# Issue order of the first feature pair's up-projection weight differences in the gate/up phase of `Ffn`

A Trainium2 kernel in Tile, reviewed for correctness before it was run.

## The reference

~~~python
import math
import jax, jax.numpy as jnp
from jax import lax
import numpy as np
D_MODEL = 1024
BATCH = 1
SEQ = 1024
DEPTH = 1
DEC_BATCH = 8
DEC_SEQ = 8
PAST_LEN = 2048
PAGE_SIZE = 128
N_META = 16
D_FF = 2816
DN_DK = 128
DN_DV = 128
DN_HEADS = D_MODEL // DN_DV
DN_CONV = 4
DN_CHUNK = 64
SWA_HD = 128
SWA_HEADS = D_MODEL // SWA_HD
SWA_KV_HEADS = SWA_HEADS // 4
SWA_GROUP = SWA_HEADS // SWA_KV_HEADS
WINDOW = 128
SWA_BLOCK = 128
RMS_EPS = 1e-6
L2_EPS = 1e-6
DN_QK_W = DN_HEADS * DN_DK
DN_V_W = DN_HEADS * DN_DV
DN_CONV_W = 2 * DN_QK_W + DN_V_W
SWA_Q_W = SWA_HEADS * SWA_HD
SWA_KV_W = SWA_KV_HEADS * SWA_HD
IN_SIZES = (DN_CONV_W, DN_V_W, DN_HEADS, DN_HEADS, SWA_Q_W, SWA_KV_W, SWA_KV_W, D_MODEL, D_MODEL)
D_IN = sum(IN_SIZES)
kernel_name = 'hybrid_gdn_swa_macaron_step'
def rms_norm(x, g):
    xf = x.astype(jnp.float32)
    y = xf * lax.rsqrt(jnp.mean(xf * xf, axis=-1, keepdims=True) + RMS_EPS)
    return (y * g.astype(jnp.float32)).astype(x.dtype)
def l2_normalize(x):
    return x * lax.rsqrt(jnp.sum(x * x, axis=-1, keepdims=True) + L2_EPS)
def swiglu(x, w_gate, w_up, w_down):
    return (jax.nn.silu(x @ w_gate) * (x @ w_up)) @ w_down
def half_ffn(h, g_pre, g_post, w_gate, w_up, w_down):
    return h + 0.5 * rms_norm(swiglu(rms_norm(h, g_pre), w_gate, w_up, w_down), g_post)
def causal_conv(xp, w):
    k_w = w.shape[0]
    t = xp.shape[1] - (k_w - 1)
    out = xp[:, 0:t] * w[0]
    for j in range(1, k_w):
        out = out + xp[:, j:j + t] * w[j]
    return out
def alibi_slopes():
    return jnp.exp2(-8.0 * jnp.arange(1, SWA_HEADS + 1, dtype=jnp.float32) / SWA_HEADS)
def gated_delta_chunked(q, k, v, beta, g):
    n, t, h, dk = q.shape
    dv = v.shape[-1]
    c = DN_CHUNK
    nz = t // c
    def blocks(x):
        return jnp.moveaxis(x.reshape((n, nz, c) + x.shape[2:]), 2, 3)
    q, k, v, beta, g = (blocks(x) for x in (q, k, v, beta, g))
    gc = jnp.cumsum(g, axis=-1)
    causal = jnp.tril(jnp.ones((c, c), bool))
    strict = jnp.tril(jnp.ones((c, c), bool), -1)
    diff = gc[..., :, None] - gc[..., None, :]
    decay = jnp.where(causal, jnp.exp(jnp.where(causal, diff, 0.0)), 0.0)
    kk = jnp.einsum('nzhid,nzhjd->nzhij', k, k)
    a_mat = jnp.where(strict, beta[..., :, None] * kk * decay, 0.0) + jnp.eye(c, dtype=q.dtype)
    rhs = jnp.concatenate([v * beta[..., None], k * (beta * jnp.exp(gc))[..., None]], axis=-1)
    sol = lax.linalg.triangular_solve(a_mat, rhs, left_side=True, lower=True, unit_diagonal=True)
    u_base, w = sol[..., :dv], sol[..., dv:]
    qk = jnp.einsum('nzhid,nzhjd->nzhij', q, k) * decay
    q_dec = q * jnp.exp(gc)[..., None]
    k_dec = k * jnp.exp(gc[..., -1:] - gc)[..., None]
    c_dec = jnp.exp(gc[..., -1])
    def step(s, xs):
        u_b, w_c, qk_c, qd_c, kd_c, cd_c = xs
        u = u_b - jnp.einsum('nhcd,nhde->nhce', w_c, s)
        o = jnp.einsum('nhcd,nhde->nhce', qd_c, s) + jnp.einsum('nhij,nhje->nhie', qk_c, u)
        s = s * cd_c[..., None, None] + jnp.einsum('nhcd,nhce->nhde', kd_c, u)
        return s, o
    xs = tuple(jnp.moveaxis(x, 1, 0) for x in (u_base, w, qk, q_dec, k_dec, c_dec))
    s0 = jnp.zeros((n, h, dk, dv), jnp.float32)
    s, o = lax.scan(step, s0, xs)
    o = jnp.transpose(o, (1, 0, 3, 2, 4)).reshape(n, t, h, dv)
    return o, s
def gated_delta_prompt(q, k, v, beta, g):
    pad = (-q.shape[1]) % DN_CHUNK
    def padf(x):
        return jnp.pad(x, ((0, 0), (pad, 0)) + ((0, 0),) * (x.ndim - 2))
    o, s = gated_delta_chunked(padf(q), padf(k), padf(v), padf(beta), padf(g))
    return o[:, pad:], s
def gated_delta_recurrent(q, k, v, beta, g, s0):
    def step(s, xs):
        q_t, k_t, v_t, b_t, g_t = xs
        s = s * jnp.exp(g_t)[..., None, None]
        u = b_t[..., None] * (v_t - jnp.einsum('nhd,nhde->nhe', k_t, s))
        s = s + k_t[..., :, None] * u[..., None, :]
        return s, jnp.einsum('nhd,nhde->nhe', q_t, s)
    xs = tuple(jnp.moveaxis(x, 1, 0) for x in (q, k, v, beta, g))
    s, o = lax.scan(step, s0.astype(jnp.float32), xs)
    return jnp.moveaxis(o, 0, 1), s
def sink_softmax(scores, dist, mask, sinks, slopes):
    m = slopes.reshape(SWA_KV_HEADS, SWA_GROUP, 1, 1)
    logits = jnp.where(mask, scores - m * jnp.minimum(dist, WINDOW).astype(jnp.float32), -jnp.inf)
    sink = jnp.broadcast_to(sinks.astype(jnp.float32).reshape(SWA_KV_HEADS, SWA_GROUP, 1, 1), logits.shape[:-1] + (1,))
    return jax.nn.softmax(jnp.concatenate([logits, sink], axis=-1), axis=-1)[..., :-1]
def swa_banded(q, k, v, sinks, slopes, n_keep):
    n, t = q.shape[:2]
    pad = (-t) % SWA_BLOCK
    nb = (t + pad) // SWA_BLOCK
    def padf(x):
        return jnp.pad(x, ((0, 0), (pad, 0), (0, 0), (0, 0)))
    def band(x):
        xb = x.reshape(n, nb, SWA_BLOCK, SWA_KV_HEADS, SWA_HD)
        prev = jnp.concatenate([jnp.zeros_like(xb[:, :1]), xb[:, :-1]], axis=1)
        return jnp.concatenate([prev, xb], axis=2)
    qb = padf(q).reshape(n, nb, SWA_BLOCK, SWA_KV_HEADS, SWA_GROUP, SWA_HD).astype(jnp.float32)
    kb, vb = band(padf(k)), band(padf(v))
    k_meta, v_meta = k[:, :N_META], v[:, :N_META]
    pos = (jnp.arange(t + pad) - pad).reshape(nb, SWA_BLOCK)
    kpos = jnp.concatenate([pos - SWA_BLOCK, pos], axis=1)
    dist_meta = pos[:, :, None] - jnp.arange(N_META)[None, None, :]
    dist_band = pos[:, :, None] - kpos[:, None, :]
    dist = jnp.concatenate([dist_meta, dist_band], axis=-1)
    mask = jnp.concatenate([dist_meta >= 0,
                            (dist_band >= 0) & (dist_band <= WINDOW) & (kpos[:, None, :] >= N_META)], axis=-1)
    scale = SWA_HD ** -0.5
    scores = jnp.concatenate([
        jnp.einsum('nbqkgd,nskd->nbkgqs', qb, k_meta.astype(jnp.float32)),
        jnp.einsum('nbqkgd,nbskd->nbkgqs', qb, kb.astype(jnp.float32))], axis=-1) * scale
    p = sink_softmax(scores, dist[:, None, None], mask[:, None, None], sinks, slopes).astype(v.dtype)
    o = (jnp.einsum('nbkgqs,nskd->nbqkgd', p[..., :N_META], v_meta)
         + jnp.einsum('nbkgqs,nbskd->nbqkgd', p[..., N_META:], vb))
    o = o.reshape(n, t + pad, SWA_HEADS, SWA_HD)[:, pad:]
    return o, (k_meta, v_meta, k[:, -n_keep:], v[:, -n_keep:])
def swa_step(q, k, v, k_meta, v_meta, k_buf, v_buf, sinks, slopes):
    n, t = q.shape[:2]
    w = k_buf.shape[1]
    k_all = jnp.concatenate([k_buf.astype(k.dtype), k], axis=1)
    v_all = jnp.concatenate([v_buf.astype(v.dtype), v], axis=1)
    qg = q.reshape(n, t, SWA_KV_HEADS, SWA_GROUP, SWA_HD).astype(jnp.float32)
    qpos = PAST_LEN + jnp.arange(t)
    kpos = PAST_LEN - w + jnp.arange(w + t)
    dist_meta = qpos[:, None] - jnp.arange(N_META)[None, :]
    dist_band = qpos[:, None] - kpos[None, :]
    dist = jnp.concatenate([dist_meta, dist_band], axis=-1)
    mask = jnp.concatenate([dist_meta >= 0,
                            (dist_band >= 0) & (dist_band <= WINDOW) & (kpos[None, :] >= N_META)], axis=-1)
    scale = SWA_HD ** -0.5
    scores = jnp.concatenate([
        jnp.einsum('ntkgd,nskd->nkgts', qg, k_meta.astype(jnp.float32)),
        jnp.einsum('ntkgd,nskd->nkgts', qg, k_all.astype(jnp.float32))], axis=-1) * scale
    p = sink_softmax(scores, dist, mask, sinks, slopes).astype(v.dtype)
    o = (jnp.einsum('nkgts,nskd->ntkgd', p[..., :N_META], v_meta.astype(v.dtype))
         + jnp.einsum('nkgts,nskd->ntkgd', p[..., N_META:], v_all))
    return o.reshape(n, t, SWA_HEADS, SWA_HD), (k_all[:, -w:], v_all[:, -w:])
def token_mixer(u, conv_hist, w_in, conv_w, a_log, dt_bias, dn_norm_w, w_out, dn_core, swa_core):
    n, t, _ = u.shape
    f32 = jnp.float32
    split_at = np.cumsum(IN_SIZES)[:-1].tolist()
    qkv_pre, z, b, a, sq, sk, sv, g_dn, g_swa = jnp.split(u @ w_in, split_at, axis=-1)
    xp = jnp.concatenate([conv_hist.astype(u.dtype), qkv_pre], axis=1)
    new_conv = xp[:, -(DN_CONV - 1):]
    qkv = jax.nn.silu(causal_conv(xp, conv_w)).astype(f32)
    dq, dk, dv = jnp.split(qkv, [DN_QK_W, 2 * DN_QK_W], axis=-1)
    dq = l2_normalize(dq.reshape(n, t, DN_HEADS, DN_DK)) * (DN_DK ** -0.5)
    dk = l2_normalize(dk.reshape(n, t, DN_HEADS, DN_DK))
    dv = dv.reshape(n, t, DN_HEADS, DN_DV)
    beta = jax.nn.sigmoid(b.astype(f32))
    g = -jnp.exp(a_log.astype(f32)) * jax.nn.softplus(a.astype(f32) + dt_bias.astype(f32))
    o_dn, s_new = dn_core(dq, dk, dv, beta, g)
    o_dn = rms_norm(o_dn, dn_norm_w) * jax.nn.silu(z.astype(f32).reshape(n, t, DN_HEADS, DN_DV))
    o_dn = o_dn.reshape(n, t, DN_V_W).astype(u.dtype)
    o_sw, swa_states = swa_core(sq.reshape(n, t, SWA_HEADS, SWA_HD),
                                sk.reshape(n, t, SWA_KV_HEADS, SWA_HD),
                                sv.reshape(n, t, SWA_KV_HEADS, SWA_HD))
    o_sw = o_sw.reshape(n, t, SWA_Q_W)
    y = jax.nn.sigmoid(g_dn) * o_dn + jax.nn.sigmoid(g_swa) * o_sw
    return y @ w_out, (new_conv, s_new.astype(u.dtype)) + swa_states
def setup_inputs(seed: int = 0) -> dict:
    key = jax.random.key(seed)
    ks = jax.random.split(key, 40)
    f32 = jnp.float32
    cnt = [0]
    def nk():
        cnt[0] += 1
        return ks[cnt[0] - 1]
    def nrm(shape, scale):
        return jax.random.normal(nk(), shape, f32) * scale
    def gain(width):
        return 1.0 + 0.05 * jax.random.normal(nk(), (DEPTH, width), f32)
    n_keep = min(WINDOW, PAST_LEN)
    inp = {}
    inp['x_prompt'] = nrm((BATCH, SEQ, D_MODEL), 1.0)
    inp['x_sample'] = nrm((DEC_BATCH, DEC_SEQ, D_MODEL), 1.0)
    inp['state_dn_conv'] = nrm((DEPTH, DEC_BATCH, DN_CONV - 1, DN_CONV_W), 1.0)
    inp['state_dn_ssm'] = nrm((DEPTH, DEC_BATCH, DN_HEADS, DN_DK, DN_DV), 0.05)
    inp['cache_swa_meta_k'] = nrm((DEPTH, DEC_BATCH, N_META, SWA_KV_HEADS, SWA_HD), 1.0)
    inp['cache_swa_meta_v'] = nrm((DEPTH, DEC_BATCH, N_META, SWA_KV_HEADS, SWA_HD), 1.0)
    inp['cache_swa_k'] = nrm((DEPTH, DEC_BATCH, n_keep, SWA_KV_HEADS, SWA_HD), 1.0)
    inp['cache_swa_v'] = nrm((DEPTH, DEC_BATCH, n_keep, SWA_KV_HEADS, SWA_HD), 1.0)
    inp['meta_tokens'] = nrm((N_META, D_MODEL), 1.0)
    inp['ffn1_norm_pre'] = gain(D_MODEL)
    inp['ffn1_norm_post'] = gain(D_MODEL)
    inp['ffn1_w_gate'] = nrm((DEPTH, D_MODEL, D_FF), D_MODEL ** -0.5)
    inp['ffn1_w_up'] = nrm((DEPTH, D_MODEL, D_FF), D_MODEL ** -0.5)
    inp['ffn1_w_down'] = nrm((DEPTH, D_FF, D_MODEL), D_FF ** -0.5)
    inp['mix_norm_pre'] = gain(D_MODEL)
    inp['mix_norm_post'] = gain(D_MODEL)
    inp['w_in'] = nrm((DEPTH, D_MODEL, D_IN), D_MODEL ** -0.5)
    inp['dn_conv_w'] = nrm((DEPTH, DN_CONV, DN_CONV_W), DN_CONV ** -0.5)
    inp['dn_a_log'] = jnp.log(jax.random.uniform(nk(), (DEPTH, DN_HEADS), f32, 1.0, 16.0))
    dt = jnp.exp(jax.random.uniform(nk(), (DEPTH, DN_HEADS), f32, math.log(1e-3), math.log(1e-1)))
    inp['dn_dt_bias'] = dt + jnp.log(-jnp.expm1(-dt))
    inp['dn_norm_w'] = gain(DN_DV)
    inp['swa_sinks'] = nrm((DEPTH, SWA_HEADS), 0.5)
    inp['w_out'] = nrm((DEPTH, D_MODEL, D_MODEL), D_MODEL ** -0.5)
    inp['ffn2_norm_pre'] = gain(D_MODEL)
    inp['ffn2_norm_post'] = gain(D_MODEL)
    inp['ffn2_w_gate'] = nrm((DEPTH, D_MODEL, D_FF), D_MODEL ** -0.5)
    inp['ffn2_w_up'] = nrm((DEPTH, D_MODEL, D_FF), D_MODEL ** -0.5)
    inp['ffn2_w_down'] = nrm((DEPTH, D_FF, D_MODEL), D_FF ** -0.5)
    return inp
def reference(x_prompt, x_sample, state_dn_conv, state_dn_ssm, cache_swa_meta_k, cache_swa_meta_v,
              cache_swa_k, cache_swa_v, meta_tokens, ffn1_norm_pre, ffn1_norm_post, ffn1_w_gate,
              ffn1_w_up, ffn1_w_down, mix_norm_pre, mix_norm_post, w_in, dn_conv_w, dn_a_log,
              dn_dt_bias, dn_norm_w, swa_sinks, w_out, ffn2_norm_pre, ffn2_norm_post, ffn2_w_gate,
              ffn2_w_up, ffn2_w_down):
    slopes = alibi_slopes()
    n_keep = min(WINDOW, PAST_LEN)
    def run_layer(h, l, conv_hist, dn_core, swa_core):
        h = half_ffn(h, ffn1_norm_pre[l], ffn1_norm_post[l], ffn1_w_gate[l], ffn1_w_up[l], ffn1_w_down[l])
        y, st = token_mixer(rms_norm(h, mix_norm_pre[l]), conv_hist, w_in[l], dn_conv_w[l], dn_a_log[l],
                            dn_dt_bias[l], dn_norm_w[l], w_out[l], dn_core, swa_core)
        h = h + rms_norm(y, mix_norm_post[l])
        h = half_ffn(h, ffn2_norm_pre[l], ffn2_norm_post[l], ffn2_w_gate[l], ffn2_w_up[l], ffn2_w_down[l])
        return h, st
    n_p = x_prompt.shape[0]
    meta = jnp.broadcast_to(meta_tokens.astype(x_prompt.dtype)[None], (n_p, N_META, D_MODEL))
    hp = jnp.concatenate([meta, x_prompt], axis=1)
    hs = x_sample
    p_st, s_st = [], []
    for l in range(DEPTH):
        conv0 = jnp.zeros((n_p, DN_CONV - 1, DN_CONV_W), hp.dtype)
        hp, st = run_layer(hp, l, conv0, gated_delta_prompt,
                           lambda q, k, v, l=l: swa_banded(q, k, v, swa_sinks[l], slopes, n_keep))
        p_st.append(st)
        hs, st = run_layer(hs, l, state_dn_conv[l],
                           lambda q, k, v, b, g, l=l: gated_delta_recurrent(q, k, v, b, g, state_dn_ssm[l]),
                           lambda q, k, v, l=l: swa_step(q, k, v, cache_swa_meta_k[l], cache_swa_meta_v[l],
                                                         cache_swa_k[l], cache_swa_v[l], swa_sinks[l], slopes))
        s_st.append(st)
    p_conv, p_ssm, p_meta_k, p_meta_v, p_win_k, p_win_v = [jnp.stack(a) for a in zip(*p_st)]
    s_conv, s_ssm, s_win_k, s_win_v = [jnp.stack(a) for a in zip(*s_st)]
    y_prompt = hp[:, N_META:]
    return (y_prompt, hs, p_conv, p_ssm, p_meta_k, p_meta_v, p_win_k, p_win_v, s_conv, s_ssm, s_win_k, s_win_v)
_drawn_inputs = setup_inputs
def setup_inputs(seed=0):
    import zlib
    import numpy as np
    out = dict(_drawn_inputs(seed))
    spreads = {}
    factors = {'cache_swa_meta_k': 3.92,
     'cache_swa_meta_v': 3.094,
     'swa_sinks': 8.0,
     'ffn2_norm_post': 3.608}
    for name, (base, spread) in spreads.items():
        noise = np.random.default_rng([zlib.crc32(name.encode()), seed]).standard_normal(out[name].shape)
        drawn = base * np.exp(spread * noise) if base else spread * noise
        out[name] = __import__('jax').numpy.asarray(drawn.astype(out[name].dtype))
    for name, factor in factors.items():
        out[name] = (out[name] * factor).astype(out[name].dtype)
    return out
~~~

## The kernel before

This version deadlocked:

~~~text
DeadlockException: Deadlock detected!
Tile T_170_902 (needed by I-903, InstTensorTensor from kernel.py::174) is waiting for a slot of tag 'T' of pool 'T' (bufs=3); all of that tag's slots are held by T_153_820, T_166_894, T_167_896.
Tile raw_218_1304 (needed by I-1305, InstDMACopy from kernel.py::168) is waiting for a slot of tag 'raw' of pool 'raw' (bufs=8); all of that tag's slots are held by raw_149_789, raw_150_791, raw_163_888, raw_164_890, raw_194_1130, raw_195_1132, raw_196_1134, raw_197_1136.
If the tiles on a line above must be live at the same time, raise bufs= for their tag or give some of them another tag.
  line 1853, in kernel: with tile.TileContext(nc, schedule_with_timeline_sim=True) as tc:
~~~

Parts that the change does not touch are left out, as marked.

~~~python
import itertools
from contextlib import ExitStack
import numpy as np
import concourse.bass as bass
import concourse.tile as tile
from concourse import mybir
F32 = mybir.dt.float32
F32R = mybir.dt.float32r
BF16 = mybir.dt.bfloat16
AF = mybir.ActivationFunctionType
ALU = mybir.AluOpType
AX = mybir.AxisListType
PSUM = bass.MemoryType.PSUM
DRAM = bass.MemoryType.DRAM
P = 128
D = 1024
KD = D // P
DFF = 2816
NF = DFF // P
NTOK = 1104
EPS = 1e-6
TILES = [(t * 128, 128) for t in range(8)] + [(1024, 80)]
CHUNKS = [(0, 512), (512, 256), (768, 336)]
CW = 512
CHUNK_TILES = [(0, 1, 2, 3), (4, 5), (6, 7, 8)]
WHOLE = tuple((i, 0, n) for i, (_, n) in enumerate(CHUNKS))
PIECES = ((0, 0, 256), (0, 256, 256)) + WHOLE[1:]
WHERE = [(i, TILES[t][0] - CHUNKS[i][0]) for i in range(3) for t in CHUNK_TILES[i]]
def f32(ap):
    return ap.bitcast(F32)
class Ctx:
# ... lines 32 to 37 left out
    def pool(self, es, name, bufs=1, space=None, side="left"):
        kw = {"bufs": bufs}
        if space is not DRAM:
            kw["side"] = side
        if space is not None:
            kw["space"] = space
        if space is not DRAM:
            kw["reuse_waits"] = "tile"
        return es.enter_context(self.tc.tile_pool(name=name, **kw))
    def t(self, pool, shape, dt=F32, tag=None, bufs=None):
        kw = {} if bufs is None else {"bufs": bufs}
        return pool.tile(shape, dt, tag=tag, name=self.name(tag), **kw)
# ... lines 50 to 84 left out
            c.nc.scalar.copy(hi, ps[:, k:k + 4])
            c.nc.vector.tensor_tensor(out=lo, in0=ps[:, k:k + 4], in1=f32(hi), op=ALU.subtract)
    return evac
def mm3_steps(nc, ps, w, x, k_range, first=True, last=True):
    n = len(k_range)
    for i, (wh, wl, xh, xl) in enumerate((*w(k), *x(k)) for k in k_range):
        nc.tensor.matmul(ps, wh, xh, start=first and i == 0, stop=False)
        yield
        nc.tensor.matmul(ps, wh, xl, start=False, stop=False)
        yield
        nc.tensor.matmul(ps, wl, xh, start=False, stop=last and i == n - 1)
        yield
def mm3(*args):
    drain(mm3_steps(*args))
def drain(steps):
    for _ in steps:
        pass
def weave(*streams):
    order = sorted((a + (b - a) * (i + 0.5) / n, j) for j, (g, a, b, n) in enumerate(streams) for i in range(n))
    for _, j in order:
        next(streams[j][0], None)
    for g, *_ in streams:
        drain(g)
def chained(*gens):
    for g in gens:
        yield from g
def steps_of(g, n):
    return itertools.islice(g, n)
def new_chunk(c, pool, i):
    return tuple(c.t(pool, [P, KD, CHUNKS[i][1]], F32R, tag=f"x{x}{i}") for x in "hl")
FAST = ((0, 0), (0, 1), (1, 0))
class Ffn:
    def __init__(self, c, names, I, ntok, h_d, plain):
        self.c, self.nc, self.h_d, self.plain = c, c.nc, h_d, plain
        wg, wu, wd = (I[n] for n in names)
        self.src = {"g": wg, "u": wu, "d": wd}
        self.order = (plain[0], *(f for f in range(NF // 2) if f not in plain), plain[1])
        self.half = ntok // 2
        self.tail = self.half - 512
        self.parts = ((0, 256), (256, self.half))
        self.rows = [P] * 8 + [2 * self.tail]
        self.X = {p: [None, None] for p in range(1, 8)}
        self.st, self.ready, self.early, self.fin, self.late = {}, {}, {}, {}, iter(())
    def x_tiles(self, pool, p, parts):
        for i in parts:
            lo, hi = self.parts[i]
            self.X[p][i] = tuple(self.c.t(pool, [P, 4, hi - lo], F32R, tag=f"x{p}{i}{x}") for x in "hl")
    def place(self, psum, p, i, o, src, n):
        c, nc = self.c, self.nc
        ps = c.t(psum, [P, 4, P], tag="tr")
        for k in range(4):
            nc.tensor.transpose(ps[:, k, :n], src[:n, k * P:(k + 1) * P], c.ident[:n, :n])
        hi, lo = (x[:, :, o:o + n] for x in self.X[p][i])
        nc.scalar.copy(hi, ps[:, :, :n])
        nc.vector.tensor_tensor(out=lo, in0=ps[:, :, :n], in1=f32(hi), op=ALU.subtract)
    def where(self, t):
        return (1, 256, self.tail) if t == 8 else (t % 4 // 2, t % 2 * P, P)
    def left(self, psum, x, t):
        i, o, n = self.where(t)
        for p, h in ((1, 0), (2, 512)):
            self.place(psum, p, i, o, x[:, h:h + 512], n)
            yield
    def right(self, pool, psum, x, y, t):
        nc = self.nc
        i, o, n = self.where(t)
        x1, x2, y1, y2 = x[:n, 0:512], x[:n, 512:], y[:n, 0:512], y[:n, 512:]
        s = self.c.t(pool, [P, 512], tag="sum", bufs=2)[:n]
        op = lambda e, out, a, b, o: e.tensor_tensor(out=out, in0=a, in1=b, op=o)
        op(nc.vector, s, y1, y2, ALU.add)
        op(nc.vector, y1, x1, y1, ALU.subtract)
        op(nc.gpsimd, x1, s, x1, ALU.subtract)
        op(nc.gpsimd, x2, x2, x1, ALU.subtract)
        for p, src in ((4, y2), (5, s), (7, y1), (6, x1), (3, x2)):
            self.place(psum, p, i, o, src, n)
            yield
    def raw(self, kind, fs, names, pin=lambda op: op):
        b = [{} for _ in fs]
        for name in names:
            r, s = int(name[0]) - 1, int(name[1]) - 1
            if kind == "d":
                r, s = s, r
            for x, f in zip(b, fs):
                x[name] = self.c.t(self.rawp, [P, 512], tag="raw")
                pin(self.nc.sync.dma_start(x[name].rearrange("p (k t) -> p k t", t=P),
                                           self.src[kind][f + s * (NF // 2)][:, 4 * r:4 * r + 4]))
        return b
    def difference(self, b, name, x, y, pin=lambda op: op):
        if name not in b:
            b[name] = self.c.t(self.tp, [P, 512], tag="T")
            pin(self.nc.vector.tensor_tensor(out=b[name], in0=b[x], in1=b[y], op=ALU.subtract))
        return b[name]
    def w_op(self, b, p, key=None):
        if key in self.ready:
            return self.ready.pop(key)
        c, nc, made = self.c, self.nc, lambda *a: self.difference(b, *a)
        if p == 4:
            made("T1", "12", "11")
            s = made("T2", "22", "T1")
            nc.vector.tensor_tensor(out=s, in0=b["21"], in1=s, op=ALU.subtract)
        elif p == 7:
            s = made("T3", "22", "12")
        elif p == 5:
            s = made("T1", "12", "11")
        elif p == 6:
            made("T1", "12", "11")
            s = made("T2", "22", "T1")
        else:
            s = b[{1: "11", 2: "21", 3: "22"}[p]]
        return self.w_split(self.wp, s)
    def w_split(self, pool, s):
        hi, lo = (self.c.t(pool, [P, 512], F32R, tag=f"w{x}") for x in "hl")
        self.nc.scalar.copy(hi, s)
        self.nc.gpsimd.tensor_tensor(out=lo, in0=s, in1=f32(hi), op=ALU.subtract)
        return hi, lo
    def ahead(self, pool, tag):
        for kind in "gu":
            r = f32(self.c.t(pool, [P, KD, P], F32R, tag=tag))
            self.nc.sync.dma_start(r, self.src[kind][self.order[0]])
            r = r.rearrange("p k t -> p (k t)")
            for p, name in ((1, "11"), (2, "21")):
                b = {name: r[:, 512 * (p - 1):512 * p]}
                self.ready[self.order[0], kind, p] = self.w_op(b, p)
    def sixth_ahead(self):
        b, = self.raw("g", self.order[:1], ("11", "12", "22"), self.c.tc.keep_in_program_order)
        t = self.c.t(self.rawp, [P, 512], tag="raw")
        for out, x, y in ((t, b["12"], b["11"]), (b["22"], b["22"], t)):
            self.nc.vector.tensor_tensor(out=out, in0=x, in1=y, op=ALU.subtract)
        self.ready[self.order[0], "g", 6] = self.w_split(self.wp, b["22"])
    def view(self, ps, parts):
        return ps[:, 256 + self.parts[parts[0]][0]:256 + self.parts[parts[-1]][1]]
    def cols(self, a, parts):
        return a[:, self.parts[parts[0]][0]:self.parts[parts[-1]][1]]
    def product(self, ps, w, p, parts, first):
        for k in range(4):
            for a, b in FAST:
                for i in parts:
                    self.nc.tensor.matmul(self.view(ps, (i,)), w[a][:, k * P:(k + 1) * P], self.X[p][i][b][:, k, :],
                                          start=first and k + a + b == 0, stop=k == 3 and a == 1, skip_group_check=not first)
                yield
    def v(self, tag):
        return self.c.t(self.vp[tag], [P, self.half], tag=tag)
    def gate_up(self, f, kind, prods, b, parts=(0, 1), a_bank="A"):
        nc = self.nc
        st = self.st.setdefault((f, kind), {})
        for p in prods:
            w = self.w_op(b, p, (f, kind, p)) if (p, "w") not in st else st[p, "w"]
            if len(parts) == 1:
                st[p, "w"] = w
            bank = {1: a_bank, 2: a_bank, 6: "B", 7: "B", 4: "B", 5: "C", 3: "C"}[p]
            first = p not in (2, 3)
            if bank == "B" or first and bank not in st:
                st[bank] = self.c.t(self.pb[bank], [P, 1024], tag=bank)
            yield from self.product(st[bank], w, p, parts, first)
            ps, sl = self.view(st[bank], parts), lambda a: self.cols(a, parts)
            if p == 1:
                if "s" not in st:
                    st["s"] = self.v("s" + kind)
                nc.scalar.copy(sl(st["s"]), ps)
            elif p == 2:
                if kind == "g":
                    if f not in self.h11:
                        self.h11[f] = self.v("g11")
                    nc.scalar.activation(sl(self.h11[f]), ps, AF.Silu)
                else:
                    h = sl(self.h11[f])
                    nc.vector.tensor_tensor(out=h, in0=h, in1=ps, op=ALU.mult)
            else:
                out, x = {6: ("u2", "s"), 7: ("s", "u2"), 4: ("s", "s"), 3: ("u2", "u2"), 5: (None, None)}[p]
                if out:
                    if out not in st:
                        st[out] = self.v(out + kind)
                    nc.vector.tensor_tensor(out=st[out], in0=st[x], in1=ps, op=ALU.add)
                if p == 7:
                    st["u3"] = self.v("u3" + kind)
                    st["third"] = nc.vector.tensor_tensor(out=st["u3"], in0=st["s"], in1=self.view(st["C"], parts),
                                                          op=ALU.add).ins
            if len(parts) == 2 and p != 6:
                next(self.late, None)
    def hidden(self, f):
        c, nc = self.c, self.nc
        g, u = self.st[f, "g"], self.st[f, "u"]
        op = lambda out, x, y, o: nc.vector.tensor_tensor(out=out, in0=x, in1=y, op=o)
        stores = []
        def times(key):
            (nc.vector if f == self.order[-1] and key != "u3" else nc.gpsimd).tensor_tensor(out=g[key], in0=g[key], in1=u[key], op=ALU.mult)
            return g[key]
        def split(p, s):
            hs = c.t(self.hsp, [P, 2, self.half], F32R, tag="hs")
            if f == self.order[-1] and p not in (1, 4):
                nc.vector.tensor_copy(hs[:, 0], s)
            else:
                nc.scalar.copy(hs[:, 0], s)
            op(hs[:, 1], s, f32(hs[:, 0]), ALU.subtract)
            stores.append((self.h_d[f, p - 1].rearrange("p (x t) -> p x t", x=2), f32(hs)))
        def store(queue=nc.sync if f == self.order[-1] else nc.scalar):
            for x in stores:
                queue.dma_start(*x)
            stores.clear()
        h11 = self.h11.pop(f)
        split(1, h11)
        h22 = times("u3")
        yield
        store(nc.scalar)
        split(4, h22)
        h21 = times("s")
        yield
        store(nc.scalar)
        h12 = times("u2")
        if f in self.plain:
            split(8, h21)
            yield
            store()
            split(2, h12)
            yield
            store()
            yield
            return
        s1, s2 = self.v("S1"), self.v("S2")
        op(s1, h21, h22, ALU.add)
        op(s2, s1, h11, ALU.subtract)
        split(5, s1)
        yield
        store()
        split(2, h12)
        op(s1, h12, s2, ALU.subtract)
        yield
        store()
        split(6, s2)
        yield
        store()
        op(h21, h11, h21, ALU.subtract)
        split(7, h21)
        yield
        store()
        split(3, s1)
        yield
        store()
        yield
    def open_sums(self, es, side):
        c = self.c
        one = c.pool(es, "act0", bufs=2, side=side)
        self.vp = {t: one for t in ("sg", "su", "g11")}
        self.h11 = {}
    def open_rest(self, es, side):
        two = self.c.pool(es, "act1", side=side)
        self.vp.update({t: two for t in ("u2g", "u3g", "u2u", "u3u", "S1", "S2")})
        self.hsp = self.c.pool(es, "hs", bufs=4, side=side)
    def start(self, i, split):
        f = self.order[i]
        b = self.early.pop(f, None) or {k: {} if (f, k, 1) in self.ready else self.raw(k, (f,), ("11", "21"))[0]
                                        for k in "gu"}
        for parts in ((0,), (1,)) if split else ((0, 1),):
            for p in (1, 2):
                for kind in "gu":
                    yield from self.gate_up(f, kind, (p,), b[kind], parts, "A" if kind == "g" else "C")
        for kind in "gu":
            for key in ("A", "C", (1, "w"), (2, "w")):
                self.st[f, kind].pop(key, None)
    def up(self, started):
        for i, f in enumerate(self.order):
            blocks = {}
            for kind in "gu":
                b, = blocks.get(kind) or self.raw(kind, (f,), ("11", "12", "22", "21"))
                for p in (6, 5, 7, 4, 3) if i < started else (1, 6, 5, 7, 2, 4, 3):
                    drain(self.gate_up(f, kind, (p,), b))
                    if kind == "g" and p in (7, 4, 3):
                        key = {7: "u3", 4: "s", 3: "u2"}[p]
                        st = self.st[f, kind]
                        self.nc.scalar.activation(st[key], st[key], AF.Silu)
                    if i == 0 and kind == "g" and p == 7:
                        blocks["u"] = self.raw("u", (f,), ("11", "12", "22", "21"))
                        with self.c.tc.issue_after(st["third"]):
                            self.ready[f, "u", 6] = self.w_op(blocks["u"][0], 6)
                    if kind == "u" and p == 7 and i < started or p == 2 and kind == "u":
                        drain(self.late)
                        self.late = self.hidden(f)
                        next(self.late)
    def values(self, hbp, group, p):
        hb = [self.c.t(hbp, [P, 2, self.half], F32R, tag="hb") for _ in group]
        for x, f in zip(hb, group):
            self.nc.sync.dma_start(f32(x), self.h_d[f, p - 1].rearrange("p (x t) -> p x t", x=2))
        return hb
    def turns(self, ds, items, parts):
        ps = {}
        for d in ds:
            self.psy.append(self.psy.pop(0))
            ps[d] = self.c.t(self.psy[-1], [P, 1024], tag="y")
        for j, (w, hb) in enumerate(items):
            for d in ds:
                for x, y in FAST:
                    for i in parts:
                        lo, hi = self.parts[i]
                        self.nc.tensor.matmul(self.view(ps[d], (i,)), w[x][:, d * P:(d + 1) * P], hb[:, y, lo:hi],
                                              start=j + x + y == 0, stop=j == len(items) - 1 and x == 1)
        for d in ds:
            yield d, self.view(ps[d], parts)
    def down(self, groups, accp, hbp, last_hbp=lambda hbp: hbp):
        c, nc = self.c, self.nc
        acc = self.acc = {p: c.t(q, [P, 4, self.half], tag=f"acc{p}") for q, ps in accp for p in ps}
        dve = lambda out, x, y: nc.vector.tensor_tensor(out=out, in0=x, in1=y, op=ALU.add)
        pool = lambda out, x, y: nc.gpsimd.tensor_tensor(out=out, in0=x, in1=y, op=ALU.add)
        part = lambda p, d, parts: self.cols(acc[p][:, d], parts)
        both = (0, 1)
        for vi, group in enumerate(groups[:-1]):
            got, ahead = {}, iter(())
            if vi == 0:
                runs = (1, 2, 3, 6, 5, 7, 4)
                b = self.raw("d", group, ("11", "21"))
                got[1] = self.values(hbp, group, 1)
                for x, y in zip(b, self.raw("d", group, ("22", "12"))):
                    x.update(y)
            else:
                runs = (1, 6, 5, 2, 7, 4, 3)
                b = self.raw("d", group, ("11", "12", "22", "21"))
            for p in runs:
                if p in (6, 4):
                    for x in b:
                        self.difference(x, "T1", "12", "11", c.tc.keep_in_program_order if vi == 0 else lambda op: op)
                if p == 4:
                    for x in b:
                        self.difference(x, "T2", "22", "T1")
                w = [self.w_op(x, p) for x in b]
                items = list(zip(w, got.pop(p, None) or self.values(hbp, group, p)))
                for ds in ((0,), (1,), (2, 3)) if len(group) > 2 else ((0,), (1,), (2,), (3,)):
                    for d, v in self.turns(ds, items, both):
                        if vi == 0:
                            nc.scalar.copy(part(p, d, both), v)
                        else:
                            dve(part(p, d, both), part(p, d, both), v)
                        yield
        group = groups[-1]
        b = self.raw("d", group, ("11", "21", "12", "22"))
        first = [self.values(hbp, group, p) for p in (1, 2)]
        w = {name: [self.w_split(self.wp2 if name[1] == "1" else self.wp, x[name]) for x in b]
             for name in ("11", "21", "12", "22")}
        hbp2 = last_hbp(hbp)
        adds = [[(pool, 6, 1), (dve, 2, 1)], [(dve, 3, 5), (pool, 7, 6)], [(dve, 3, 6)], [(pool, 4, 7)], [(dve, 5, 7)], [], [],
                []]
        def beside(n):
            for op, p, q in adds[n]:
                for d in range(4):
                    op(part(p, d, both), part(p, d, both), part(q, d, both))
        def block(q, column, hb, ds, parts):
            items = [(x, y) for row, h in zip("12", hb) for x, y in zip(w[row + column], h)]
            for d, v in self.turns(ds, items, parts):
                dve(part(q, d, parts), part(q, d, parts), v)
                yield
        for n, (q, column, ds) in enumerate((q, column, ds) for q, column in ((2, "1"), (3, "2"))
                                            for ds in (((0,), (1,)), ((2,), (3,)) if q == 2 else ((2, 3),))):
            beside(n)
            for d in ds:
                yield from block(q, column, first, d, both)
        second = [self.values(hbp2, group, p) for p in (8, 4)]
        beside(4)
        for i in range(2):
            for q, column in ((4, "1"), (5, "2")):
                for ds in ((0, 1), (2,), (3,)) if i == 0 and q == 4 and hbp2 is hbp else ((0,), (1,), (2,), (3,)):
                    yield from block(q, column, second, ds, (i,))
    def feature_half(self, ps, t, h):
        c, nc, a = self.c, self.nc, self.acc
        n = self.rows[t]
        tl = a[6][:, :, 0:4 * self.tail].rearrange("p i (j t) -> p i j t", j=2)
        if t in (4, 8):
            q, o = (2, 0) if t == 4 else (4, self.tail)
            nc.scalar.copy(tl[:, 2 * h:2 * h + 2, :, o:o + self.tail],
                           a[q + h][:, :, 512:].rearrange("p (i j) t -> p i j t", j=2))
        for d in range(4):
            src = tl[:, 2 * h + d // 2, d % 2] if t == 8 else a[(2 if t < 4 else 4) + h][:, d, t % 4 * P:t % 4 * P + P]
            nc.tensor.transpose(ps[:n, d, :], src, c.ident)
    def end(self, psum, pool, t, finish):
        c, n = self.c, self.rows[t]
        ps = c.t(psum, [P, KD, P], tag="tr")
        for h in range(2):
            self.feature_half(ps[:, 4 * h:4 * h + 4], t, h)
        self.fin[t] = finish(t, n, ps.rearrange("p k t -> p (k t)"), pool, psum)
        next(self.fin[t])
    def spare(self, pool, t):
        if t % 4 < 2:
            return self.c.t(pool, [P, D], tag="y")
        return self.acc[1].rearrange("p d t -> p (d t)")[:, t % 4 * D - 2 * D:t % 4 * D - D]
    def left_over(self, t, own):
        if t < 4 or t == 8:
            return own
        return self.acc[2 if t < 6 else 3].rearrange("p d t -> p (d t)")[:, t % 2 * D:t % 2 * D + D]
    def tail_steps(self, psum, pool, finish, what):
        for t in what:
            if t is None:
                pass
            elif isinstance(t, tuple):
                next(self.fin[t[0]], None)
            else:
                self.end(psum, pool, t, finish)
            yield
def post_add(c, pool, y, n, g, res, dump):
    nc = c.nc
    r = rstd(c, pool, y, n, 1.0 / D, 4.0 * EPS, "p", dump)
    nc.vector.scalar_tensor_tensor(out=y[:n], in0=y[:n], scalar=r[:n, 0:1], in1=g[:n], op0=ALU.mult, op1=ALU.mult)
    nc.gpsimd.tensor_tensor(out=y[:n], in0=y[:n], in1=res[:n], op=ALU.add)
def post_norm(c, pool, src, y, n, g, res):
    r = rstd(c, pool, src, n, 4.0 / D, 4.0 * EPS, "p")
    c.nc.vector.tensor_tensor(out=y[:n], in0=src[:n], in1=g[:n], op=ALU.mult)
    c.nc.vector.scalar_tensor_tensor(out=y[:n], in0=y[:n], scalar=r[:n, 0:1], in1=res[:n], op0=ALU.mult, op1=ALU.add)
def load_x(c, dst, t, I):
    if t < 8:
        late_load(c, dst, I["x_prompt"][0, t * P:(t + 1) * P, :])
    else:
        late_load(c, dst[0:64], I["x_sample"].rearrange("b s d -> (b s) d"))
        late_load(c, dst[64:80], I["meta_tokens"])
def ba_weights(c, pool, I):
    raw = c.t(pool, [P, KD, 16], tag="baraw", bufs=1)
    late_load(c, raw, I["w_ba"])
    w = c.t(pool, [P, KD, 32], F32R, tag="ba", bufs=1)
    c.nc.scalar.copy(w[:, :, 0:16], raw)
    c.nc.gpsimd.tensor_tensor(out=w[:, :, 16:32], in0=raw, in1=f32(w[:, :, 0:16]), op=ALU.subtract)
    return w
NEG = -1e30
PADW = 1131
S0C, M0C = 1027, 1115
H = 8
C_IDENT, C_TRI, C_TRI8, C_BLK8, C_TRIQ, C_MNEG, C_MNEG8 = (i * P for i in range(7))
C_SMASK = 7 * P
C_BASE = C_SMASK + 16
C_BASE0 = C_BASE + 272
C_SBIAS = C_BASE0 + 144
C_W = C_SBIAS + 304
# ... lines 510 to 541 left out
class Mixer:
    def __init__(self, c, xT, I, O, es, ba_w):
# ... lines 544 to 549 left out
        self.wp = c.pool(es, "mw", bufs=2, side="right")
        self.ek = ExitStack()
        self.pcp, self.pcs = c.pool(self.ek, "mpc", side="right"), 3
        t = lambda shape, tag, dt=F32: c.t(kp, shape, dt, tag=tag)
# ... lines 554 to 599 left out
    def w_in(self, col, raw=None, low=None):
        c, nc = self.c, self.nc
        low = low or nc.gpsimd
        raw = raw or self.w_load(col, nc.sync)
        hi = c.t(self.wp, [P, KD, P], F32R, tag="wh")
        lo = c.t(self.wp, [P, KD, P], F32R, tag="wl")
# ... lines 606 to 610 left out
    def proj_steps(self, col, evac, ntok=NTOK, order=WHOLE):
        w = self.ready.pop(col, None) or self.w_in(col)
        for piece in order:
            yield from self.proj_piece(w, piece, evac, ntok)
# ... lines 615 to 633 left out
    def before(self, rest):
        self.x = [{} for _ in range(H)]
        self.ba = self.c.t(self.pcp, [P, PADW + 3], tag="pc", bufs=3)
        raw = [self.w_load(8 + h, self.nc.scalar) for h in range(2)]
        self.ready = {8: self.w_in(8, raw[0], self.nc.vector)}
        first = self.ba_steps(), self.keys_conv(0, PIECES), self.keys_conv(1, PIECES)
        for j, (order, streams) in enumerate(zip(((0, 1, 0, 1), (2, 2, 0), (1, 2)), rest)):
            count = [(16, 24, 24)[i] for i in order]
            weave((chained(*(steps_of(first[i], n) for i, n in zip(order, count))), 0, 1, sum(count)), *streams)
            if not j:
                with self.c.tc.issue_after(self.c.squares[-4]):
                    self.ready[9] = self.w_in(9, raw[1], self.nc.vector)
        self.first = first
    def gates(self, tp):
# ... lines 648 to 723 left out
    def conv_steps(self, j, pool, tag, bufs, out, order=WHOLE):
# ... lines 725 to 739 left out
        pool = pool()
        st = c.t(pool, [P, 27], tag="cst", bufs=2)
        nc.gpsimd.tensor_copy(st[:, 0:24].rearrange("p (s w) -> p s w", w=3), sv[:, :, 8:11])
        nc.gpsimd.tensor_copy(st[:, 24:27], pc[:, 1024:1027])
        nc.sync.dma_start(self.O["conv"][:, j, :], st)
        cv = c.t(pool, [P, PADW], tag=tag, bufs=bufs)
        nc.gpsimd.tensor_scalar(out=cv, in0=pc[:, 0:PADW], scalar1=self.cw[:, j, 0:1], scalar2=0.0,
# ... lines 747 to 838 left out
    def all_keys(self):
        c = self.c
        with ExitStack() as ek:
            self.psum = c.pool(ek, "pskeys", space=PSUM)
            self.key_constants(ek)
            self.kpool = self.qep = c.pool(ek, "keys", side="right")
            with ExitStack() as eg:
                gates = self.gates(c.pool(eg, "gt", side="right"))
                drain(self.first[0])
# ... lines 848 to 985 left out
    def swa_block(self, t, p, pool):
# ... lines 987 to 1027 left out
        for k1, tk, tag in parts:
# ... lines 1029 to 1037 left out
            yield
        if not t:
            yield
        po = self.ps([P, 4, P], "po")
# ... lines 1042 to 1053 left out
    def swa_sample(self, g, pool, tmp):
# ... lines 1055 to 1066 left out
        for half in range(2):
# ... lines 1068 to 1075 left out
            nc.vector.tensor_tensor(out=s[:, half, 0:152], in0=self.scst[:, 416 + g * 152:416 + (g + 1) * 152], in1=ps[:, :152], op=ALU.add)
            if not half:
                yield
        self.softmax(pool, s, 152, 2, "s")
# ... lines 1080 to 1110 left out
    def window(self, pool, es):
        c = self.c
        self.hd, self.qep = {}, pool
        el = ExitStack()
        solve = iter(self.solve_steps(c.pool(el, "lanes", side="right")))
        n_solve = 14 + 62 + 4
        def solving(g, n, every):
            for i, _ in enumerate(g):
                if i % every == 0:
                    next(solve, lambda: None)()
                yield
        with ExitStack() as et:
            tmp = c.pool(et, "swat")
            kv = self.swa_kv(pool, tmp)
            left = next(kv)
            weave((solving(self.q1, 0, 6), 0, 1, 72), (left, 0.15, 0.95, 3))
            drain(kv)
        ss = [ExitStack(), ExitStack()]
        blocks = self.swa_blocks(pool)
        for p in range(4):
            side = []
# ... lines 1132 to 1139 left out
            else:
                fill = solving(chained(*self.swa_q(2 * p + 2), *self.swa_q(2 * p + 3)), 0, 10)
            weave((fill, 0, 0.85 if p == 3 else 1, 146 if p == 3 else 289), (steps_of(blocks, 40 if p < 3 else 55), 0, 1, 40 if p < 3 else 55),
                  *side)
            for st in solve if p == 2 else ():
                st()
            if p > 1:
                ss[p - 2].close()
    def z_gate(self, h, pool, done=None):
        c, nc = self.c, self.nc
        Z = self.hd[h]["Z"] = c.t(pool, [P, 1088], tag="Z")
# ... lines 1151 to 1157 left out
        if done:
            ws = self.w_in(24 + h), self.w_in(44 + h)
            beside = iter(())
            for i in (2, 0, 1):
                for j, _ in enumerate(chained(*(self.proj_piece(w, WHOLE[i], evac(first), 1088)
                                                for w, first in zip(ws, (True, False))))):
                    if j >= 14 and j % 4 == 2:
                        next(beside, None)
                    yield
# ... lines 1167 to 1192 left out
    def prep(self, h, g, pool):
        c, nc = self.c, self.nc
        T = lambda shape, tag, bufs=None, dt=F32: c.t(pool, shape, dt, tag=tag, bufs=bufs)
# ... lines 1196 to 1198 left out
        R = x["R", g] = T([P, 4, P], f"R{g}")
# ... lines 1200 to 1251 left out
    def prep8(self, h, pool):
        c, nc, I = self.c, self.nc, self.I
        T = lambda shape, tag, bufs=None, dt=F32: c.t(pool, shape, dt, tag=tag, bufs=bufs)
# ... lines 1255 to 1291 left out
    def chain(self, h, pool):
        c, nc = self.c, self.nc
        T = lambda shape, tag, bufs=None, dt=F32: c.t(pool, shape, dt, tag=tag, bufs=bufs)
# ... lines 1295 to 1320 left out
        S = T([P, P], "S", 3)
# ... lines 1322 to 1332 left out
        for t in range(8):
# ... lines 1334 to 1357 left out
            S = S2
# ... lines 1359 to 1377 left out
    def emit(self, h, pool):
        nc = self.nc
        x = self.hd[h]
        Z = x["Z"]
# ... lines 1382 to 1426 left out
    def run(self, mg, es):
        c = self.c
        self.all_keys()
        self.ek.close()
        with ExitStack() as e:
            self.psum = c.pool(e, "psswa", space=PSUM)
            self.window(c.pool(e, "swa"), es)
        with ExitStack() as e:
            self.psum = c.pool(e, "psheads", space=PSUM)
            pool = c.pool(e, "heads", side="right")
            self.persistent(pool)
            self.heads(pool, mg)
class Merge:
# ... lines 1440 to 1566 left out
    def run(self, f2, es):
# ... lines 1568 to 1570 left out
        self.f2_d = c.pool(es, "keptd", space=DRAM)
        pso = ExitStack()
        self.psum = c.pool(pso, "pso", space=PSUM, side="right")
        order = (0, 4, 1, 5, 2, 8, 6, 3, 7)
        y = self.load(order[1])
        self.finish(0, P, self.o0, c.t(self.pool, [P, H, P], F32R, tag="yh").rearrange("p h t -> p (h t)"))
        for i in range(1, 9):
# ... lines 1578 to 1580 left out
            done = []
            if i > 1 and order[i - 2] != 6:
                g, n = self.feed(order[i - 2])
                done = [(g, 0.6, 0.95, n)]
# ... lines 1585 to 1587 left out
def body(tc, I, O):
    nc = tc.nc
    with ExitStack() as es:
        es.enter_context(tc.manual_schedule(engines={mybir.EngineType.PE}))
        c = Ctx(tc)
        cp = c.pool(es, "const")
        dp = c.pool(es, "scratch", space=DRAM)
        ex, em, ew, e1 = ExitStack(), ExitStack(), ExitStack(), ExitStack()
        c.squares, c.factors = [], []
        c.ident = c.t(cp, [P, P], tag="ident")
# ... lines 1598 to 1603 left out
        def gain(name, pool):
            if name not in gains:
                gains[name] = c.t(pool, [P, D], tag="g_" + name, bufs=1)
                late_load(c, gains[name], bcast_rows(I[name][0]))
# ... lines 1608 to 1610 left out
        GROUPS = ((0, 1), (2, 3, 4), (5, 6), (7, 8), (9, 10))
        f1 = Ffn(c, ("ffn1_w_gate", "ffn1_w_up", "ffn1_w_down"), I, NTOK,
                 c.t(dp, [NF // 2, 8, P, NTOK], tag="hid1"), GROUPS[-1])
        f2 = Ffn(c, ("ffn2_w_gate", "ffn2_w_up", "ffn2_w_down"), I, 1088,
                 c.t(dp, [NF // 2, 8, P, 1088], tag="hid2"), GROUPS[-1])
        ea, ea1, eb, ep = ExitStack(), ExitStack(), ExitStack(), ExitStack()
        for p in (3, 4, 2, 7, 5, 6, 1):
            f1.x_tiles(c.pool(ea, f"xs{p}", side="right"), p, (0, 1))
# ... lines 1619 to 1624 left out
        def tiles_in():
# ... lines 1626 to 1648 left out
            for j, t in enumerate(order):
# ... lines 1650 to 1657 left out
                else:
                    yield from f1.right(xin, ptr, xs[-8 if t == 8 else t - 4], xs[t], t)
                    if j + 2 < len(order):
                        load(order[j + 2])
                if 1 < j and j + 2 < len(order):
                    norm(order[j + 2])
        tr = tiles_in()
# ... lines 1665 to 1684 left out
        hbp = c.pool(eb, "hb", bufs=5, side="right")
        er = ExitStack()
        f1.rawp = c.pool(er, "raw", bufs=10, side="right")
        def last_hbp(_):
# ... lines 1689 to 1724 left out
        em.close()
        ea, ea1, eb, ep = ExitStack(), ExitStack(), ExitStack(), ExitStack()
        f2.wp = c.pool(ea, "w", bufs=4)
        for p in (3, 4, 2, 6, 5, 1, 7):
# ... lines 1729 to 1763 left out
        def finish2(t, n, ps, pool, psum):
            res = f2.left_over(t, c.t(pool, [P, D], tag="res") if t < 4 or t == 8 else None)
            t0 = TILES[t][0]
            nc.sync.dma_start(res[:n], h2_d[t0:t0 + n])
# ... lines 1768 to 1775 left out
        def last_tiles(pool):
            g, state = gain("ffn2_norm_post", pool), {}
            for h, t in ((h, t) for h in range(2) for t in (6, 8, 7)):
# ... lines 1779 to 1783 left out
                f2.feature_half(ps, t, h)
                if not h:
                    res = f2.left_over(t, c.t(pool, [P, D], tag="res") if t == 8 else None)
                    nc.sync.dma_start(res[:n], h2_d[TILES[t][0]:TILES[t][0] + n])
# ... lines 1788 to 1817 left out
def lay_out(inp):
# ... lines 1819 to 1834 left out
    a["sink_rows"] = np.ascontiguousarray(np.tile(np.repeat(a["swa_sinks"][0].reshape(2, 4), 8, axis=1), (1, 4)).T)
# ... lines 1836 to 1838 left out
_OUTS = {
# ... lines 1840 to 1844 left out
def kernel(**inputs):
    import concourse.bacc as _bacc
    from concourse.bass_utils import run_bass_kernel_spmd as _run
    arrays = lay_out(inputs)
    nc = _bacc.Bacc("TRN2", target_bir_lowering=False, num_devices=1)
    I = {k: nc.dram_tensor(f"in_{k}_dram", a.shape, mybir.dt.from_np(a.dtype), kind="ExternalInput").ap()
         for k, a in arrays.items()}
    O = {k: nc.dram_tensor(f"out_{k}_dram", s, F32, kind="ExternalOutput").ap() for k, s in _OUTS.items()}
    with tile.TileContext(nc, schedule_with_timeline_sim=True) as tc:
        body(tc, I, O)
    r = _run(nc, [{f"in_{k}_dram": a for k, a in arrays.items()}], core_ids=[0]).results[0]
# ... lines 1856 to 1862 left out
~~~

## The change

In the first trip of `up`, the raw blocks of the up weights are again loaded when the loop reaches kind "u", after all gate products have been written. The two Vector differences that build the sixth up operand are queued behind the Vector add that forms the gate's `u3`, recorded as `st["third"]`. Each up block then follows the same tile order as every other feature, and the early differences cannot take Vector time ahead of the add.

~~~diff
--- before.py
+++ after.py
@@ -226,9 +226,12 @@
     def gate_up(self, f, kind, prods, b, parts=(0, 1), a_bank="A"):
         nc = self.nc
         st = self.st.setdefault((f, kind), {})
         for p in prods:
-            w = self.w_op(b, p, (f, kind, p)) if (p, "w") not in st else st[p, "w"]
+            with ExitStack() as behind:
+                if (p, kind, f) == (6, "u", self.order[0]):
+                    behind.enter_context(self.c.tc.issue_after(self.st[f, "g"]["third"]))
+                w = self.w_op(b, p, (f, kind, p)) if (p, "w") not in st else st[p, "w"]
             if len(parts) == 1:
                 st[p, "w"] = w
             bank = {1: a_bank, 2: a_bank, 6: "B", 7: "B", 4: "B", 5: "C", 3: "C"}[p]
             first = p not in (2, 3)
@@ -341,21 +344,16 @@
             for key in ("A", "C", (1, "w"), (2, "w")):
                 self.st[f, kind].pop(key, None)
     def up(self, started):
         for i, f in enumerate(self.order):
-            blocks = {}
             for kind in "gu":
-                b, = blocks.get(kind) or self.raw(kind, (f,), ("11", "12", "22", "21"))
+                b, = self.raw(kind, (f,), ("11", "12", "22", "21"))
                 for p in (6, 5, 7, 4, 3) if i < started else (1, 6, 5, 7, 2, 4, 3):
                     drain(self.gate_up(f, kind, (p,), b))
                     if kind == "g" and p in (7, 4, 3):
                         key = {7: "u3", 4: "s", 3: "u2"}[p]
                         st = self.st[f, kind]
                         self.nc.scalar.activation(st[key], st[key], AF.Silu)
-                    if i == 0 and kind == "g" and p == 7:
-                        blocks["u"] = self.raw("u", (f,), ("11", "12", "22", "21"))
-                        with self.c.tc.issue_after(st["third"]):
-                            self.ready[f, "u", 6] = self.w_op(blocks["u"][0], 6)
                     if kind == "u" and p == 7 and i < started or p == 2 and kind == "u":
                         drain(self.late)
                         self.late = self.hidden(f)
                         next(self.late)
~~~

## The check

The check is the build for the chip, then a run in the instruction-level simulator with its race detector on. The run must end, and the outputs must be finite and agree with the reference within bounds. The ways it can end:

A. it passes
B. a data race: two accesses to the same memory (SBUF, PSUM or DRAM) that nothing orders, a PSUM bank conflict among them
C. a semaphore race: a wait that different increments can meet, or an increment or clear that is not ordered with a wait and can change what the wait sees
D. deadlock or hang: instructions wait on each other for ever, whether the build finds the cycle, the simulator stops, or the run times out
E. NaN or inf turns up in an output or on the way
F. wrong values: finite, but they differ from the reference by more than the check allows
G. a read of memory that was never written or still holds another tile's data, or an access out of bounds
H. the build refuses the kernel: no space, an operand or instruction that the hardware rules do not allow, or a check of the builder such as low-precision accumulation
I. the chip stops the program with an error

## The review, before the run

**Slots of tag T (3).** This is where the earlier version stuck.
- For `order[0]`, gate p=5 writes T1, and p=7 then wrote T3.
- The early `w_op(blocks["u"][0], 6)` next took two more slots for the up T1 and T2.
- Gate p=4 then needed its own T2 while gate T1, up T1 and up T2 were held. That is four live tiles against three slots.

In the new order the gate writes T1 (p=5), T3 (p=7) and T2 (p=4). If `sixth_ahead` did not serve p=6, it writes T1 and T2 at p=6 and T3 at p=7 instead.
- Gate T1 is last read by `s = made("T2", "22", "T1")` or by the p=5 split. T3 dies after its split. T2 dies after the p=4 split.
- Only then come up T1 and T2 (p=6) and up T3 (p=7). Up T1's last reader is the p=5 split, so T2 and T3 are live at p=7.
- The program-order peak is two live tiles, or three if a split lags. Slots are granted in code order, so a later tile cannot overtake the gate's T2.

**Slots of tag raw (8 in the reported pool).** The gate's four and the up's four fill the pool. The next feature's loads wait for the gate's blocks, which depend on gate differences, splits and products that are already earlier in order. The raw line in the old report followed from the T block.

**The new edge.** `issue_after(self.st[f, "g"]["third"])` covers only `w_op`, so on Vector it catches the two `difference` calls of up p=6.
- `third` depends on gate p=5 in bank C, gate p=7's split and product, and `st["s"]`. None of these needs an up tile.
- PE is in manual program order, and gate p=7 precedes every up product in `up`. The edge points backward in program order and closes no cycle.
- `third` reads `s` and C and writes `u3`. The differences read raw blocks and write T. They share no bytes, so an edge without a semaphore suffices. Slot reuse and data dependencies are tracked separately.

**Existence of `third`.** `st["third"]` is set at p=7 for any kind. `up` runs all of "g" before "u", in both p orders. `start` only runs p=1 and p=2, and pops only "A", "C" and the weight keys. No KeyError arises in either Ffn.

**Generator and context.** The `with ExitStack() as behind` block contains no `yield`, so the context cannot leak into woven streams. `ExitStack` is imported, and the earlier version used `issue_after(st["third"])` in the same way and traced past it.

**`ready` keys.** Nothing now stores `(f, "u", 6)`, so `w_op` computes it from `b`. The gate's sixth may still come from `sixth_ahead`, which computes 22 − (12 − 11), the same expression as T2.

**Weight slots.** The up pair for p=6 is now allocated just before its product. It no longer stays live across gate p=4 and p=3, so pressure on `wh`/`wl` falls.

**PSUM.** A `[P, 1024]` tile spans two banks, and `view` starts at column 256. Part 0 is columns 256–511 and part 1 starts at 512, so each part stays inside one bank. Each part's opening `start` therefore clears a different bank, consistent with the Trainium skill's PSUM page on zero regions. p=3 adds into C after `third` has read it; that write-after-read is on tracked tiles and in program order.

**Numerics.** Operands, split and product order are unchanged for every p, so the values are those of an ordinary feature.

**Least trusted place.** The T and raw pools around the first trip of `up`, where slot pressure and the added edge meet. Beyond that, the earlier build's scheduling stopped in `up`, so it gives no evidence about how later phases schedule or run. The diff changes those only where f2 runs the same `gate_up` and `up`.

Chances: A 0.86, B 0.02, C 0.01, D 0.06, E 0.01, F 0.02, G 0.01, H 0.01, I 0.00.

Forecast: A

## The result

The version passed the check. It also gave the right result on a Trainium2 chip.

## Why

**What stopped the earlier build.** Counting tile and instruction numbers through the first trip of `up` identifies each holder in the report and the waiting T tile. After gate `raw_149` and `raw_150` come a bank tile, 24 matmuls, the `u2` tile and its add. The next tile is `T_153_820`, so the gate's p=6 took its operand from `ready`, and `T_153` is gate T1, written for p=5.

After gate p=7 the old hoist made the up raws and then `T_166` and `T_167`, which are up T1 and up T2. `T_170_902` comes next, at gate p=4. Its writer I-903 is `s = made("T2", "22", "T1")`.

In code order the three holders come first and the waiter last:
- Gate T1 could not be freed, because I-903 itself reads it.
- Up T1 was still needed by the split of up p=5, and up T2 by the split of up p=4. Both splits stand after gate p=4 in the code.
- Those splits take `wh`/`wl` tiles. Tiles of one tag are first written in code order, so gate p=4's pair comes before them, and that pair needs T2.

Three slots were therefore held by tiles whose release lay at or behind the waiter.

**The raw line was a consequence.** By the same count `raw_149` and `raw_150` are the gate's "22" and "21", which p=4 and p=3 still had to read. `raw_163` and `raw_164` are the up block's "12" and "22". `raw_194` to `raw_197` are the next feature's gate block. `raw_218` is beyond these.

**Why the new order holds.** `b, = self.raw(kind, (f,), ("11", "12", "22", "21"))` now loads the up block, and the up p=6 `w_op` runs, only when `kind` is "u". The tag T sequence in this trip is gate T1, T3, T2, then up T1, T2, T3. When up T1 asks for a slot, the last readers of all three gate tiles stand earlier in the code. When up T3 is made, up T1's last reader, the p=5 split, also stands earlier. Every wait for a T slot in this trip now points backward.

**The edge.** `behind.enter_context(self.c.tc.issue_after(self.st[f, "g"]["third"]))` holds the two up differences behind the gate's `u3` add on Vector. That add depends on gate products and on `st["s"]`, and on no up tile, so the edge closes no cycle. `third` is set at p=7, and `up` finishes "g" before "u", so the key exists. The `with` block has no `yield`. The edge orders issue only, and nothing rests on it for data: the differences read raw blocks and up T1 and write T tiles, and the add reads `s` and C and writes `u3`.

**Numbers.** The operand for up p=6 is still 22 − (12 − 11), followed by the same `w_split`. The product order on the tensor engine is as before. What has moved is when the up raws are loaded and when the operand is prepared.

**Slips that would bring it back (not run).** One is hoisting any pair of T tiles that outlives gate p=4 ahead of gate T2. A different fault, a missing key, would come from reading `third` before gate p=7.

**Not settled.** No run shows this version without the edge, so its effect on time is unknown. A fourth T slot with the old hoist was also not run, so it is not known whether that would have been enough.

## On a chip

A simulator pass alone does not show that an order without a semaphore is enough on silicon: the Trainium skill's page on VectorE perf modes reports stale same-engine reads with no semaphore between two Vector instructions. Here the code shows no shared bytes across the added edge, and the version did give the right result on a chip. Nothing shown measures what the change does to run time.

## The review in hindsight

The forecast was right. The deciding step was the slot count for tag T: "That is four live tiles against three slots" for the old order, and then "Only then come up T1 and T2 (p=6) and up T3 (p=7)" for the new one. The check that the edge points backward closed the route to a deadlock that the edge itself could have opened, and the check that `third` exists ruled out a missing key.

Three steps were looser than they needed to be. The review left open whether `sixth_ahead` served p=6, although the tile and instruction numbers in the report settle it: the load of `raw_150`, a bank tile, 24 matmuls, `u2` and its add fit exactly between `raw_150_791` and `T_153_820`. It also stated that the raw line "followed from the T block" without identifying the holders, which the same count would have done. It did not say why up T1 and up T2 could not be released early, namely that their last splits take `wh`/`wl` tiles behind gate p=4's pair.

## What to carry to other kernels

When work for a later step is hoisted ahead of an earlier one, list the tiles it takes from each tag and find the last reader of each. If that reader stands after a waiter for the same tag and something keeps it from running before the waiter, as the `wh`/`wl` order did here, the tiles must fit beside everything the waiter needs, or the build deadlocks. Moving the hoisted work back to its own place removed the hold here without a larger pool. For an issue edge added with such a move, check that it starts from an instruction that stands earlier in the code and waits for none of the moved work's tiles. Where the code that makes the tiles is in view, the tile and instruction numbers in a deadlock report can be counted through it to name the holders.
